# A change to a kernel

A Trainium2 kernel in raw Bass. Each change is traced through the code before it is run; then its result is given, and at the end why.

## The inputs

From the reference program:

~~~python
D_MODEL = 2048
BATCH = 1
SEQ = 256
DEPTH = 1
GRID_W = 64
CTX_LEN = 256
EPS = 1e-6
F32 = jnp.float32
SSD_D_INNER = 2048
SSD_HEADDIM = 64
SSD_HEADS = SSD_D_INNER // SSD_HEADDIM
SSD_GROUPS = 4
SSD_STATE = 128
SSD_CHUNK = 128
SSD_CONV = 5
SSD_GN = SSD_GROUPS * SSD_STATE
SSD_XBC = SSD_D_INNER + 2 * SSD_GN
HY_WIDTH = 2048
HY_ORDER = 2
HY_SHORT = 3
HY_EMB = 33
HY_BANDS = (HY_EMB - 1) // 2
HY_FILTER_HIDDEN = 64
HY_DECAY_TARGET = 1e-2
HY_FAST_DECAY_PCT = 0.3
HY_SLOW_DECAY_PCT = 1.5
N_BRANCH = 2
COL_Z = 0
COL_XBC = COL_Z + SSD_D_INNER
COL_DT = COL_XBC + SSD_XBC
COL_HY = COL_DT + 2 * SSD_HEADS
COL_GATE = COL_HY + (HY_ORDER + 1) * HY_WIDTH
IN_COLS = COL_GATE + N_BRANCH * D_MODEL
MOE_GROUPS = 4
MOE_PER_GROUP = 4
MOE_EXPERTS = MOE_GROUPS * MOE_PER_GROUP
MOE_HIDDEN = 512
MOE_TOPK = 2
kernel_name = 'hybrid_ssd_hyena_hmoe_dit_block'
~~~

The reference program's inputs, by name, type and shape:

~~~text
x: float32 [1, 256, 2048]
c: float32 [1, 2048]
ctx: float32 [1, 256, 2048]
c_ctx: float32 [2048]
ada_w: float32 [1, 2048, 12288]
ada_b: float32 [1, 12288]
norm1_g: float32 [1, 2048]
w_in: float32 [1, 2048, 15424]
ssd_conv_w: float32 [1, 5, 3072]
ssd_conv_b: float32 [1, 3072]
ssd_dt_bias: float32 [1, 2, 32]
ssd_a_log: float32 [1, 2, 32]
ssd_d: float32 [1, 32]
ssd_norm_g: float32 [1, 2048]
w_ssd_out: float32 [1, 2048, 2048]
hy_conv_w: float32 [1, 3, 6144]
hy_conv_b: float32 [1, 6144]
hy_f_w1: float32 [1, 33, 64]
hy_f_b1: float32 [1, 64]
hy_f_freq1: float32 [1, 64]
hy_f_w2: float32 [1, 64, 64]
hy_f_b2: float32 [1, 64]
hy_f_freq2: float32 [1, 64]
hy_f_w3: float32 [1, 64, 8192]
hy_bias: float32 [1, 2, 2048]
w_hy_out: float32 [1, 2048, 2048]
gate_b: float32 [1, 4096]
w_o: float32 [1, 2048, 2048]
norm2_g: float32 [1, 2048]
moe_w_rg: float32 [1, 2048, 4]
moe_b_rg: float32 [1, 4]
moe_w_re: float32 [1, 2048, 16]
moe_b_re: float32 [1, 16]
moe_w_gate: float32 [1, 16, 2048, 512]
moe_w_up: float32 [1, 16, 2048, 512]
moe_w_down: float32 [1, 16, 512, 2048]
final_g: float32 [2048]
~~~

## The kernel

This version passes the check below. Parts that the changes do not touch are left out, as marked.

~~~python
import math
from contextlib import ExitStack
import numpy as np
import concourse.bass as bass
from concourse import mybir
F32 = mybir.dt.float32
F32R = mybir.dt.float32r
ACT = mybir.ActivationFunctionType
ALU = mybir.AluOpType
AX_X = mybir.AxisListType.X
ds = bass.ds
P = 128
# ... lines 13 to 19 left out
HEADS, HDIM, GROUPS, STATE, CONV = 32, 64, 4, 128, 5
GH = HEADS // GROUPS
GC = GH * HDIM
# ... lines 23 to 48 left out
def shape_constants():
# ... lines 50 to 60 left out
    dec = np.stack([decay[o] for o in order], axis=1)
    dec[0, 3] = 0.0
# ... lines 63 to 69 left out
    fwd = np.stack([np.cos(even_re * at), np.cos(odd * at), np.sin(even_im * at), np.sin(odd * at)], axis=1)
# ... lines 71 to 78 left out
    return {"tri": as32(tri.transpose(1, 0, 2)), "feats": as32(feats.T), "decay": as32(dec),
            "fwd": as32(fwd), "spec": as32(spec), "idft": as32(inv),
            "slots": as32(np.tile(np.arange(P), (P, 1)))}
class Steps:
    def __init__(self, sem):
        self.sem, self.base, self.i, self.per, self.local = sem, 0, None, 0, 0
    def inc(self, ins):
        ins.then_inc(self.sem, 1)
        self.local += 1
        return self.at()
# ... lines 89 to 91 left out
    def own(self, eng, ins):
        eng.wait_ge(self.sem, self.inc(ins))
    def enter(self, i, per, start=0):
        self.base, self.local, self.i, self.per = self.base + self.local - start * per, 0, i, per
    def leave(self, end):
        assert self.local == self.per, (self.local, self.per)
        self.base, self.local, self.i = self.base + end * self.per, 0, None
# ... lines 99 to 147 left out
def build(nc, io, consts):
    ctx = ExitStack()
    with ctx:
        k = Box()
        addr = [(nc.sbuf_base + 63) // 64 * 64]
        end = nc.sbuf_usable_end
        def place(name, shape, dt=F32, at=None):
# ... lines 155 to 157 left out
            assert where + size <= end, (name, where + size - end)
# ... lines 159 to 170 left out
        k.own = Steps(sem("dve_own"))
        k.psum = [ctx.enter_context(nc.psum_tensor(f"bank{b}", [P, 512], F32)) for b in range(8)]
# ... lines 173 to 177 left out
        for part, name in enumerate(("h_hi", "h_lo")):
            start = k.where["h"][0] + part * 4 * 2 * KT * L
# ... lines 180 to 196 left out
        def ada_strips(pe, bank, j, w):
            kt = j // 2
            for n in range(2):
                strip = 2 * (j % 2) + n
                mm = pe.matmul(bank[32 * strip:32 * strip + 32, :], k.cpad[:, kt, :], w[:, 0, n * 512:(n + 1) * 512],
# ... lines 202 to 230 left out
        with nc.Block() as block:
# ... lines 232 to 265 left out
            def _(pe):
# ... lines 267 to 269 left out
                def ada(i, slabs):
                    for j in slabs:
                        st.wait_full(pe, i, 32, j)
                        ada_strips(pe, k.psum[i], j, st.slot(j, 1)).then_inc(s.raw_used, 1)
# ... lines 274 to 289 left out
                ada(0, range(16))
# ... lines 291 to 300 left out
                ada(0, range(16, 32))
# ... lines 302 to 306 left out
                for kt in range(KT):
                    ada(1, range(2 * kt, 2 * kt + 2))
# ... lines 309 to 313 left out
            def _(act):
# ... lines 315 to 320 left out
                for t in range(4):
                    if t:
                        act.wait_ge(own.sem, own.at())
                    own.inc(act.activation(junk[:], toks[:, t, :], ACT.Square,
# ... lines 325 to 342 left out
            def _(dve):
# ... lines 344 to 350 left out
                def sine_argument(bank, b, freq):
                    own.own(dve, dve.tensor_scalar(farg[:, 0, :], bank[:, 0:L], fvec[:, b:b + 1],
# ... lines 353 to 432 left out
        with nc.Block() as block:
# ... lines 434 to 598 left out
            def _(dve):
# ... lines 600 to 602 left out
                def conv(i, p, both):
# ... lines 604 to 609 left out
                    for c in range(2):
                        own.inc(dve.tensor_scalar(acc[:, c, 0:n], pad[:, c, 0:n], w(VEC_AT["ssd_conv_w"], c),
                                                  w(VEC_AT["ssd_conv_b"], c), ALU.mult, ALU.add))
                    for tap in range(1, CONV):
                        for c in range(2):
# ... lines 615 to 619 left out
                            own.inc(ins)
# ... lines 621 to 669 left out
                    dve.wait_ge(s.exps, 1)
                    own.own(dve, dve.tensor_tensor(ex[:, 2:6, :], ex[:, 2:6, :], dtr[:], ALU.mult))
                def body(i, first=False, last=False):
                    for j in range(4):
                        st.split_lo(dve, i, 8, j)
                        if first and j == 1:
                            step_lows()
                    if not first:
                        tokens(i - 1, 0)
                        conv(i - 1, 1, True)
                    else:
                        step_copy()
                    for j in range(4, 8):
                        st.split_lo(dve, i, 8, j)
                        if first and j == 5:
                            softplus()
                    if not first:
                        tokens(i - 1, 1)
                    conv(i, 0, not last)
                    if first:
                        decay_rest()
                body(0, first=True)
                with dve.Fori(1, 5) as i:
                    own.enter(i, 20, 1)
                    body(i)
                    own.leave(5)
                body(5, last=True)
                conv(5, 1, False)
        st.done += 48
        st.base += 48
        ch, cl = k.where["h_hi"][0] + 4 * KT * L, k.where["h_lo"][0] + 4 * KT * L
        k.y = place("y", [P, TT, D], at=ch)
        h0 = place("p3_h0", [P, 2, GC], at=cl)
        hin = place("p3_hin", [P, 2, GC], at=after("p3_h0"))
        cbm = place("p3_cbm", [P, TT, 2, P], at=after("p3_hin"))
        bg = place("p3_bg", [P, 4, P], at=after("p3_cbm"))
        spans0 = place("p3_spans0", [P, 2, 4, P], at=after("p3_bg"))
        hi0, lo0 = k.where["w_hi"][0], k.where["w_lo"][0]
        xsg = place("p3_xsg", [P, TT, GC], at=hi0)
        bgt = place("p3_bgt", [P, L], at=after("p3_xsg"))
        cgt = place("p3_cgt", [P, L], at=after("p3_bgt"))
        tmp = place("p3_tmp", [P, GC], at=after("p3_cgt"))
        dec = place("p3_dec", [P, 2, 4, P], at=after("p3_tmp"))
        mix = place("p3_mix", [P, 2, 2, 4, P], at=lo0)
        spans1 = place("p3_spans1", [P, 2, 4, P], at=after("p3_mix"))
        spans = [spans0, spans1]
        assert after("p3_dec") <= hi0 + 4 * 4 * SUB and after("p3_spans0") <= cl + 4 * KT * L
        xw = place("p3_xw", [P, 6, GC], at=after("wdt"))
        arow = place("p3_arow", [P, 512], at=hi0 + 3 * 4 * SUB)
        brow = place("p3_brow", [P, 512], at=after("p3_arow"))
        assert after("p3_brow") <= after("w_hi")
        s = Box()
        (s.ada_used, s.ada_row, s.ada_dma, s.ada_sum, s.ada_free, s.staged, s.cb, s.xw, s.states, s.hin, s.yoff, s.spans, s.spans_b,
         s.between, s.dec, s.mix, s.ydiag, s.ydone) = sems(
            "p3", "ada_used", "ada_row", "ada_dma", "ada_sum", "ada_free", "staged", "cb", "xw", "states", "hin", "yoff", "spans",
            "spans_b", "between", "dec", "mix", "ydiag", "ydone")
        ada_b = io["ada_b"][0:1, 2 * D:]
        ada_rows = nc.dram_tensor("ada_rows", (1, 4 * D), F32, kind="Internal").ap()
        k.ada_rows = ada_rows[0]
        with nc.Block() as block:
            @block.sync
            def _(sp):
                st.feed(sp, GROUPS, 32, lambda i, j: ada_src(i + 2, j), s.ada_used, lambda j: z_src(0, j))
            @block.gpsimd
            def _(pool):
                pool.memset(brow[:], 0.0).then_inc(s.ada_sum, 1)
                pool.wait_ge(s.ada_sum, 1)
                pool.sem_inc(s.ada_free, 1)
                with pool.Fori(0, GROUPS) as g:
                    pool.dma_start(brow[0:P:32, :], ada_b[:, ds(g * D, D)].rearrange("a (n c) -> (a n) c", n=4)
                                   ).then_inc(s.ada_dma, 16)
                    pool.wait_ge(s.ada_dma, g * 32 + 16)
                    pool.wait_ge(s.ada_row, g + 2)
                    pool.tensor_tensor(arow[:], arow[:], brow[:], ALU.add).then_inc(s.ada_sum, 1)
                    pool.wait_ge(s.ada_sum, g + 2)
                    pool.sem_inc(k.pool_turn, 1)
                    pool.dma_start(ada_rows[:, ds(g * D, D)].rearrange("a (n c) -> (a n) c", n=4), arow[0:P:32, :]
                                   ).then_inc(s.ada_dma, 16)
                    pool.wait_ge(s.ada_dma, g * 32 + 32)
                    pool.sem_inc(s.ada_free, 1)
# ... lines 750 to 768 stand in the diff
                            pe.matmul(k.psum[1 + d][:], bg[:, TT + t, :], xw[:, 2 * d + t, :],
# ... lines 770 to 782 stand in the diff
                        if z >= 2:
                            pe.wait_ge(s.dec, g * 4 + z - 1)
                        for h in range(4):
                            o = k.psum[2 + z % 2][:, h * P:(h + 1) * P]
                            pe.matmul(o, spans[z % 2][:, 0, h, :], k.upper, start=True, stop=False)
                            mm = pe.matmul(o, spans[z % 2][:, 1, h, :], k.lower, start=False, stop=True)
                        mm.then_inc(s.between, 1)
                    def within(z):
                        pe.wait_ge(s.mix, g * 4 + z + 1)
                        c, q = z // 2, z % 2
                        for h in range(4):
                            hh = (q * 4 + h) * HDIM
                            for d in range(2):
# ... lines 796 to 812 stand in the diff
                act.sem_inc(s.ada_row, 1)
                with act.Fori(0, GROUPS) as g:
                    act.wait_ge(s.ydone, g + 1)
                    act.activation(bgt[:], k.xbc_act[:, ds(g, 1), 0:L].rearrange("p a n -> p (a n)"), ACT.Copy)
                    act.activation(cgt[:], k.ct[:, ds(g, 1), :].rearrange("p a n -> p (a n)"),
                                   ACT.Copy).then_inc(s.staged, 1)
                    def spans_b(z):
                        if z >= 2:
                            act.wait_ge(s.between, g * 4 + z - 1)
                        for h in range(4):
                            col = 4 * (z % 2) + h + HEADS
                            ins = act.activation(spans[z % 2][:, 1, h, :], k.above, ACT.Copy,
                                                 scale=adr[:, z // 2, ds(g * GH + col, 1)])
                        ins.then_inc(s.spans_b, 1)
                    def decays(z):
                        act.wait_ge(s.between, g * 4 + z + 1)
                        if z >= 2:
                            act.wait_ge(s.mix, g * 4 + z - 1)
                        act.activation(dec[:, z % 2, :, :].rearrange("p h n -> p (h n)"), k.psum[2 + z % 2][:],
                                       ACT.Exp).then_inc(s.dec, 1)
                    spans_b(0)
                    spans_b(1)
                    decays(0)
                    spans_b(2)
                    decays(1)
                    spans_b(3)
                    decays(2)
                    decays(3)
                    act.wait_ge(s.ada_used, g * 32 + 32)
                    act.wait_ge(s.ada_free, g + 1)
                    act.activation(arow[:], k.psum[0][:], ACT.Copy).then_inc(s.ada_row, 1)
            @block.vector
            def _(dve):
                own = k.own
                dve.sem_inc(s.ydone, 1)
                def heads(table, n, col, g):
                    return table[:, n, ds(g * GH + col, GH)].unsqueeze(2).to_broadcast([P, GH, HDIM])
                def by_head(a):
                    return a.rearrange("p (h n) -> p h n", h=GH)
                with dve.Fori(0, GROUPS) as g:
                    own.enter(g, 27)
                    dve.tensor_copy(bg[:], k.xb[:, :, ds(g * STATE + D, STATE)])
                    dve.tensor_copy(xsg[:], k.xb[:, 0:TT, ds(g * GC, GC)]).then_inc(s.staged, 1)
                    for d in range(2):
                        for t in range(TT):
                            own.inc(dve.tensor_tensor(by_head(xw[:, 2 * d + t, :]),
                                                      by_head(k.xb[:, TT + t, ds(g * GC, GC)]),
                                                      heads(ex, 4 + t, HEADS * d, g), ALU.mult))
                    for d in range(2):
                        ins = dve.tensor_tensor(by_head(xw[:, 4 + d, :]), by_head(k.xb[:, d, ds(g * GC, GC)]),
                                                heads(ex, 2 + d, HEADS * d, g), ALU.mult)
                        if d == 0:
                            own.inc(ins)
                    ins.then_inc(s.xw, 1)
                    def spans_f(z):
                        if z >= 2:
                            dve.wait_ge(s.between, g * 4 + z - 1)
                        for h in range(4):
                            ins = dve.tensor_scalar(spans[z % 2][:, 0, h, :], k.below,
                                                    adr[:, z // 2, ds(g * GH + 4 * (z % 2) + h, 1)], None, ALU.mult)
                        ins.then_inc(s.spans, 1)
                    spans_f(0)
                    spans_f(1)
                    dve.wait_ge(s.cb, g + 1)
                    for c in range(TT):
                        for d, table in ((0, k.upper), (1, k.lower)):
                            own.inc(dve.tensor_tensor(cbm[:, c, d, :], k.psum[5][:, c * P:(c + 1) * P],
                                                      table, ALU.mult))
                    dve.wait_ge(s.states, g + 1)
                    for d in range(2):
                        own.inc(dve.tensor_copy(h0[:, d, :], k.psum[1 + d][:]))
                    for d in range(2):
                        dve.wait_ge(own.sem, own.at(1))
                        own.inc(dve.tensor_tensor(by_head(hin[:, d, :]), by_head(h0[:, d, :]),
                                                  heads(ex, 6 + d, HEADS * d, g), ALU.mult))
                    for d in range(2):
                        dve.wait_ge(own.sem, own.at(1))
                        own.inc(dve.tensor_tensor(hin[:, d, :], hin[:, d, :], k.psum[3 + d][:], ALU.add))
                    dve.wait_ge(own.sem, own.at())
                    dve.sem_inc(s.hin, 1)
                    def mixing(z):
                        dve.wait_ge(s.dec, g * 4 + z + 1)
                        if z >= 2:
                            dve.wait_ge(s.ydiag, g * 4 + z - 1)
                        for h in range(4):
                            for d in range(2):
                                ins = dve.scalar_tensor_tensor(
                                    out=mix[:, z % 2, d, h, :], in0=dec[:, z % 2, h, :],
                                    scalar=dtr[:, z // 2, ds(g * GH + HEADS * d + 4 * (z % 2) + h, 1)],
                                    in1=cbm[:, z // 2, d, :], op0=ALU.mult, op1=ALU.mult)
                        ins.then_inc(s.mix, 1)
                    mixing(0)
                    spans_f(2)
                    mixing(1)
                    spans_f(3)
                    dve.wait_ge(s.yoff, g + 1)
                    for c, fwd, bwd in ((0, 5, 6), (1, 7, 1)):
                        y = k.y[:, c, ds(g * GC, GC)]
                        own.inc(dve.tensor_tensor(by_head(y), by_head(k.psum[fwd][:]), heads(ex, c, 0, g), ALU.mult))
                        own.own(dve, dve.tensor_tensor(by_head(tmp[:]), by_head(k.psum[bwd][:]),
                                                       heads(ex, c, HEADS, g), ALU.mult))
                        own.own(dve, dve.tensor_tensor(y, y, tmp[:], ALU.add))
                        own.own(dve, dve.tensor_tensor(by_head(tmp[:]), by_head(xsg[:, c, :]), heads(bc, 4, 0, g),
                                                       ALU.mult))
                        own.own(dve, dve.tensor_tensor(y, y, tmp[:], ALU.add))
                    mixing(2)
                    mixing(3)
                    for c in range(TT):
                        y = k.y[:, c, ds(g * GC, GC)]
                        dve.wait_ge(s.ydiag, g * 4 + 2 * c + 2)
                        own.inc(dve.tensor_tensor(y, y, k.psum[4 + c][:], ALU.add))
                    dve.wait_ge(own.sem, own.at())
                    dve.sem_inc(s.ydone, 1)
                    own.leave(GROUPS)
        st.done += 128
        k.ys_hi = place("ys_hi", [P, KT, L], F32R, at=free)
        k.ys_lo = place("ys_lo", [P, KT, L], F32R, at=after("ys_hi"))
        low = after("ys_lo")
        gz = place("p4_gz", [P, TT, GC], at=low)
        sq = place("p4_sq", [P, GC], at=after("p4_gz"))
        full4 = place("p4_full", [P, 4, L], at=after("p4_sq"))
        nrm = place("p4_nrm", [P, 8], at=after("p4_full"))
        k.merged = place("merged", [P, KT, L], at=cl)
        z = Box()
        (z.gate, z.yz, z.sq, z.ms, z.root, z.scaled, z.turned, z.full, z.hi, z.lo, z.sig, z.kept, z.kept0) = sems(
            "p4", "gate", "yz", "sq", "ms", "root", "scaled", "turned", "full", "hi", "lo", "sig", "kept", "kept0")
        def gate_out_src(half, w_out):
            def src(i, j):
                if j < 4:
                    return w_in[:, 4 * j:4 * j + 4, ds(i * 256 + COL_GATE + half * D, 256)]
                return w_out[:, 4 * (j - 4):4 * (j - 4) + 4, ds(i * 256, 256)]
            return src
        w_ssd = wview(io["w_ssd_out"][0])
        def gate_src(g, q):
            return w_in[:, 4 * q:4 * q + 4, ds(g * 256 + COL_GATE, 256)]
        def ssd_out_src(b, q):
            return w_ssd[:, 4 * q:4 * q + 4, b * 256:(b + 1) * 256]
        def hy_src(j):
            i, part, b = j // 24, j % 24 // 8, j % 8
            return w_in[:, 4 * (b % 4):4 * (b % 4) + 4, ds(i * 512 + COL_HY + part * D + (b // 4) * 256, 256)]
        GATE0, OUT0, HY0, GATE1 = 32, 36, 68, 164
        def out_step(n):
            return ((0, 0), (0, 1), (0, 2), (1, 0), (1, 1), (1, 2), (0, 3), (1, 3))[n] if n < 8 else (n // 4, n % 4)
        def branch_src(i, n):
            if n < GATE0:
                return z_src(n // 8, n % 8)
            if n < OUT0:
                return gate_src(0, n - GATE0)
            if n < HY0:
                return ssd_out_src(*out_step(n - OUT0))
            if n < GATE1:
                return hy_src(n - HY0)
            return gate_src(1 + (n - GATE1) // 4, n % 4)
        hyo_src = gate_out_src(1, wview(io["w_hy_out"][0]))
        fwd = place("p6_fwd", [P, 4, P], at=ch)
        spec = place("p6_spec", [P, 4, P], at=after("p6_fwd"))
        idft = place("p6_idft", [P, 4, L], at=after("p6_spec"))
        decay = place("p6_decay", [P, 4, 512], at=after("p6_idft"))
        assert after("p6_decay") <= ch + 4 * KT * L
        brow = place("p6_brow", [1, 512], at=k.where["tri"][0] + 4 * P)
        w3 = place("p6_w3", [P, 512], at=k.where["cpad"][0])
        pad = place("p6_pad", [P, 2, XPAD], at=low)
        v = place("p6_v", [P, 4, L], at=after("p6_pad"))
        x1 = place("p6_x1", [P, 4, L], at=after("p6_v"))
        x2 = place("p6_x2", [P, 4, L], at=after("p6_x1"))
        fold = place("p6_fold", [P, 4, 2, P], at=after("p6_x2"))
        tok = place("p6_tok", [P, 2, 512], at=after("p6_fold"))
        hs = place("p6_hs", [P, 4, 512], at=after("p6_tok"))
        ktab = place("p6_ktab", [P, 4, 512], at=after("p6_hs"))
        s = Box()
        (s.zeroed, s.tables, s.w3, s.decay, s.padded, s.summed, s.conved, s.folded, s.turned,
         s.tcopied, s.hgen, s.hmul, s.nabs, s.nadd, s.nsum, s.bfly, s.kmm, s.kcopy, s.umm, s.prod, s.vmm,
         s.z2, s.full, s.hi, s.merged, s.pool) = sems(
            "p6", "zeroed", "tables", "w3", "decay", "padded", "summed", "conved", "folded",
            "turned", "tcopied", "hgen", "hmul", "nabs", "nadd", "nsum", "bfly", "kmm", "kcopy", "umm", "prod",
            "vmm", "z2", "full", "hi", "merged", "pool")
        w3_d = io["hy_f_w3"][0].rearrange("f (o b n) -> f o b n", o=2, b=2)
        LEAD = (CONV - HY_SHORT) // 2
        NB = 31
        def lanes(i):
            return 6 if i < 4 else 7
        with nc.Block() as block:
            @block.sync
            def _(sp):
                st.feed(sp, 1, 192, branch_src, st.lo_ready, lambda j: hyo_src(0, j))
            @block.gpsimd
            def _(pool):
                pool.wait_ge(z.lo, GROUPS)
                pool.memset(pad[:], 0.0).then_inc(s.zeroed, 1)
                def load_filter(n):
                    if n:
                        pool.wait_ge(s.bfly, n)
                    o = n % 2
                    cols = slice((n // 2) * 512, (n // 2) * 512 + 512)
# ... lines 1007 to 1031 left out
                pool.dma_start(fwd[:], consts["fwd"]).then_inc(s.tables, 16)
# ... lines 1033 to 1047 left out
            def _(pe):
# ... lines 1049 to 1104 left out
                def project(b):
# ... lines 1106 to 1109 left out
                    for q in range(4):
                        j = HY0 + 4 * b + q
                        pe.wait_ge(st.lo_ready, j + 1 + st.base)
                        for c in range(2):
                            bank = k.psum[2 * (b % 2) + c]
                            for kk in range(4 if b < 24 else 0):
                                kt = 4 * q + kk
                                cols = slice(c * P, (c + 1) * P)
                                mm = pe.matmul(bank[:], st.hi(j, 4)[:, kk, cols], h_both[:, :, 0, kt, :],
                                               start=(kt == 0), stop=False)
                                mm = pe.matmul(bank[:, 0:L], st.lo(j, 4)[:, kk, cols], k.h_hi[:, 0, kt, :],
# ... lines 1121 to 1154 left out
                def turn(n):
# ... lines 1156 to 1158 left out
                    for part in range(2):
                        for c in range(4):
                            tr = pe.transpose(k.psum[4 + part][:, c * P:(c + 1) * P], fold[:, c, part, :], k.ident)
                    tr.then_inc(s.turned, 1)
                def forward(n):
                    pe.wait_ge(s.tcopied, n + 1)
                    pe.wait_ge(s.kcopy, 4 * n + 4)
                    for m in range(4):
                        mm = pe.matmul(k.psum[4 + m][:], fwd[:, m, :], tok[:, m // 2, :], start=True, stop=True)
# ... lines 1168 to 1199 left out
            def _(act):
# ... lines 1201 to 1276 left out
                def keep_turned(n):
# ... lines 1278 to 1280 left out
                    for part in range(2):
                        ins = act.activation(tok[:, part, :], k.psum[4 + part][:], ACT.Copy)
# ... lines 1283 to 1312 left out
            def _(dve):
# ... lines 1314 to 1361 left out
                def conv(b):
                    i, part, half = b // 6, b % 6 // 2, b % 2
# ... lines 1364 to 1369 left out
                    if i and part == 0:
                        dve.wait_ge(s.folded, 2 * i - 1)
                    if i and part == 1:
                        dve.wait_ge(s.folded, 2 * i)
                    if i and part == 2:
                        dve.wait_ge(s.hi, i)
                    tile = i * 4 + part * KT + 2 * half
                    dst = (v, x1, x2)[part]
# ... lines 1378 to 1383 left out
                    for c in range(2):
                        own.inc(dve.tensor_scalar(out[c], tap(c, 0), w("hy_conv_w", c), w("hy_conv_b", c),
                                                  ALU.mult, ALU.add))
                    for t in (1, 2):
                        for c in range(2):
# ... lines 1389 to 1391 left out
                            if t == 1:
                                own.inc(ins)
# ... lines 1394 to 1410 left out
                def taps(n):
                    dve.wait_ge(s.nsum, n + 1)
                    own.inc(dve.tensor_tensor(brow[:], brow[:], k.psum[6][0:1, :], ALU.mult))
                    at = 40 + 4 * (n % 2)
                    own.inc(dve.reciprocal(k.small[:, at:at + 4], k.psum[7][:, 0:4]))
                    dve.wait_ge(own.sem, own.at())
                    own.own(dve, dve.tensor_tensor(hs[0:1, 0, :], hs[0:1, 0, :], brow[:], ALU.add))
                    own.inc(dve.tensor_tensor(ktab[:, 0:2, :], hs[:, 0::2, :], hs[:, 1::2, :], ALU.add))
# ... lines 1419 to 1421 left out
                def product(n):
# ... lines 1423 to 1428 left out
                    own.inc(dve.tensor_tensor(yim[0], im[0], kim[0], ALU.mult))
                    own.inc(dve.tensor_tensor(yre[0], re[0], kre[0], ALU.mult))
                    own.inc(dve.tensor_tensor(yre[1], re[1], kre[1], ALU.mult))
                    own.inc(dve.tensor_tensor(tb, im[1], kim[1], ALU.mult))
                    own.inc(dve.tensor_tensor(ta[0:R], re[0][0:R], kim[0][0:R], ALU.mult))
                    own.inc(dve.tensor_tensor(yim[1], re[1], kim[1], ALU.mult))
                    dve.wait_ge(own.sem, own.at(4))
                    own.inc(dve.tensor_tensor(yre[0][0:R], yre[0][0:R], yim[0][0:R], ALU.subtract))
                    dve.wait_ge(own.sem, own.at(3))
                    own.inc(dve.tensor_tensor(yre[1], yre[1], tb, ALU.subtract))
                    dve.wait_ge(own.sem, own.at(1))
                    own.inc(dve.tensor_tensor(yim[0][0:R], im[0][0:R], kre[0][0:R], ALU.mult))
                    dve.wait_ge(own.sem, own.at(1))
                    own.inc(dve.tensor_tensor(tb, im[1], kre[1], ALU.mult))
                    dve.wait_ge(own.sem, own.at(1))
                    own.inc(dve.tensor_tensor(yim[0][0:R], yim[0][0:R], ta[0:R], ALU.add))
                    dve.wait_ge(own.sem, own.at(1))
                    own.inc(dve.tensor_tensor(yim[1], yim[1], tb, ALU.add))
# ... lines 1447 to 1491 left out
        hh = k.where["h_hi"][0]
        mt_lo_at, gt1_at = hh, hh + 4 * KT * L
        gt1 = place("gt1", [P, D], at=hh)
# ... lines 1495 to 1532 left out
        first = nc.alloc_sbuf_tensor_at("first", [P, MG], mybir.dt.int32, offset=after("halves8"))
# ... lines 1534 to 1537 left out
        squares = place("squares", [P, TT, D], at=hh)
# ... lines 1539 to 1604 left out
        with nc.Block() as block:
# ... lines 1606 to 1646 left out
            def _(pe):
# ... lines 1648 to 1751 left out
                def project(e, slab, q, bank):
                    n = slab(e, q)
                    pe.wait_ge(st.lo_ready, n + 1 + st.base)
                    for kk in range(2):
                        kt = 2 * q + kk
                        w = (st.hi(n, 2)[:, kk, :], st.lo(n, 2)[:, kk, :])
                        if little(e):
                            mm = mm2(k.psum[bank][:], lt[:, kt, :], w, kt == 0, kt == KT - 1)
                            continue
                        for t in range(tiles_of(e)):
                            mm = mm3(pe, k.psum[bank + t][:], acts(e, kt, t), w, kt == 0, kt == KT - 1)
                    mm.then_inc(st.w_used, 1)
                def fold(bank, a):
                    for ft in range(4):
                        mm = pe.matmul(k.psum[bank][:, ft * SM:(ft + 1) * SM], sg[:, a, ft * P:(ft + 1) * P], halves8[:],
# ... lines 1767 to 2004 left out
            def _(dve):
# ... lines 2006 to 2228 left out
                def add_up(e, n):
# ... lines 2230 to 2238 left out
                    else:
                        for t in range(TT):
                            bank = k.psum[4 + 2 * (n % 2) + t]
                            if e:
                                ins = dve.tensor_tensor(k.macc[:, t, cols], bank[:], k.macc[:, t, cols], ALU.add)
                            else:
                                ins = dve.tensor_copy(k.macc[:, t, cols], bank[:])
# ... lines 2246 to 2361 left out
~~~

## The check

Each version is built for the chip and then run in the instruction-level simulator with its race detector on. The run must end, and the outputs must be finite and agree with the reference within bounds. A version can fail by a data race, a semaphore race, a deadlock, NaN or inf, wrong values, a read of memory that it has not written, or a refusal by the build. The simulator fills memory that was never written with NaN and refuses most reads of bytes that still belong to an earlier tile.

## Change 1, to the kernel above

~~~diff
--- before.py
+++ after.py
@@ -750,19 +750,19 @@
             @block.tensor
             def _(pe):
                 with pe.Fori(0, GROUPS) as g:
-                    def ada(part):
-                        if part == 0:
+                    def ada(first, end):
+                        if first == 0:
                             pe.wait_ge(s.ada_row, g + 1)
-                        for j in range(4 * part, 4 * part + 4):
+                        for j in range(2 * first, 2 * end):
                             st.wait_full(pe, g, 32, j)
                             ada_strips(pe, k.psum[0], j, st.slot(j, 1)).then_inc(s.ada_used, 1)
+                    ada(0, 2)
                     pe.wait_ge(s.staged, g * 2 + 2)
                     for c in range(TT):
                         mm = pe.matmul(k.psum[5][:, c * P:(c + 1) * P], bgt[:, c * P:(c + 1) * P],
                                        cgt[:, c * P:(c + 1) * P], start=True, stop=True)
                     mm.then_inc(s.cb, 1)
-                    ada(0)
-                    ada(1)
+                    ada(2, 4)
                     pe.wait_ge(s.xw, g + 1)
                     for d in range(2):
                         for t in range(TT):
@@ -770,13 +770,6 @@
                                       start=(t == 0), stop=(t == TT - 1))
                     pe.matmul(k.psum[3][:], bg[:, 0, :], xw[:, 4, :], start=True, stop=True)
                     pe.matmul(k.psum[4][:], bg[:, 1, :], xw[:, 5, :], start=True, stop=True).then_inc(s.states, 1)
-                    ada(2)
-                    ada(3)
-                    pe.wait_ge(s.hin, g + 1)
-                    for bank, c, state in ((5, 0, h0[:, 0, :]), (6, 0, hin[:, 1, :]), (7, 1, hin[:, 0, :]),
-                                           (1, 1, h0[:, 1, :])):
-                        mm = pe.matmul(k.psum[bank][:], cgt[:, c * P:(c + 1) * P], state, start=True, stop=True)
-                    mm.then_inc(s.yoff, 1)
                     def between(z):
                         pe.wait_ge(s.spans, g * 4 + z + 1)
                         pe.wait_ge(s.spans_b, g * 4 + z + 1)
@@ -796,17 +789,27 @@
                                 mm = pe.matmul(k.psum[4 + c][:, hh:hh + HDIM], mix[:, z % 2, d, h, :],
                                                xsg[:, c, hh:hh + HDIM], start=(d == 0), stop=(d == 1))
                         mm.then_inc(s.ydiag, 1)
+                    def carried():
+                        pe.wait_ge(s.hin, g + 1)
+                        for bank, c, state in ((5, 0, h0[:, 0, :]), (6, 0, hin[:, 1, :]), (7, 1, hin[:, 0, :]),
+                                               (1, 1, h0[:, 1, :])):
+                            mm = pe.matmul(k.psum[bank][:], cgt[:, c * P:(c + 1) * P], state, start=True, stop=True)
+                        mm.then_inc(s.yoff, 1)
                     between(0)
+                    ada(4, 5)
                     between(1)
-                    ada(4)
+                    ada(5, 6)
+                    carried()
+                    ada(6, 8)
                     within(0)
                     between(2)
-                    ada(5)
+                    ada(8, 10)
                     within(1)
+                    ada(10, 11)
                     between(3)
-                    ada(6)
+                    ada(11, 13)
                     within(2)
-                    ada(7)
+                    ada(13, 16)
                     within(3)
             @block.scalar
             def _(act):
~~~

### Trace

1. Hunks in order.
 - Hunk 1: `ada(part)` becomes `ada(first, end)` over `range(2 * first, 2 * end)`. It touches bank 0, the weight slots and `s.ada_used`. `ada(0, 2)` now precedes the `s.staged` wait, and `ada(2, 4)` follows the `cb` matmuls (bank 5).
 - Hunk 2: after the state matmuls (banks 1, 2, 3, 4), `ada(2)`, `ada(3)`, the `s.hin` wait and the four matmuls into banks 5, 6, 7, 1 with `s.yoff` are removed.
 - Hunk 3: those lines return as `carried()`, called after `between(0)`, `ada(4, 5)`, `between(1)`, `ada(5, 6)`. The remaining `ada` calls are spread among `within` and `between`.

2. Slab coverage. The calls give j = 0..3, 4..7, 8..9, 10..11, 12..15, 16..19, 20..21, 22..25, 26..31. That is 32 slabs, in order, each once. `s.ada_used` rises by 32 per group, which matches ACT's `act.wait_ge(s.ada_used, g * 32 + 32)` and the feed's 32 per group. The count closes.

3. Does the earlier `ada(0, 2)` overwrite bank 0 while ACT still reads it? `if first == 0: pe.wait_ge(s.ada_row, g + 1)` still guards j = 0. For g = 0 the value 1 comes from `act.sem_inc(s.ada_row, 1)`. For g = 1 the value 2 comes from the ACT copy of bank 0 in group 0. The guard moved together with the first slab, so bank 0 is safe.

4. Could the early `ada` create a cycle? For g = 1 PE now needs `ada_row` 2 before `cb`. ACT makes it after `ada_used` 32 and `s.ada_free` 1. Pool raises `ada_free` to 1 before its loop, so g = 0 closes at once. For g = 1 ACT needs `ada_free` 2, which follows the second DMA of Pool's trip 0, and that trip needs `ada_row` 2, already made by ACT at the end of group 0. Nothing there depends on PE's `cb` of group 1. No cycle appears.

5. The `cb` matmuls write bank 5. DVE's last reader of the previous group is the add from `k.psum[4 + c]` with c = 1, before `dve.sem_inc(s.ydone, 1)`. ACT stages only after `act.wait_ge(s.ydone, g + 1)`, and PE waits `s.staged` at `g * 2 + 2`, one increment from DVE and one from ACT. Bank 5 is safe.

6. State matmuls, g = 0. `k.psum[1 + d]` gives banks 1 and 2, then banks 3 and 4, with `.then_inc(s.states, 1)` on the last. In later groups they wait `s.xw`, which DVE issues after `mixing(3)` of the previous group, and that waited for `s.dec` at the last exponentials. The earlier reads of banks 2 and 3 by ACT are therefore over.

7. Who reads banks 1 to 4 after `s.states`? On DVE, `h0[:, d, :]` is copied from `k.psum[1 + d][:]`, so d = 1 reads bank 2. Then `hin[:, d, :]` is added to `k.psum[3 + d][:]`, so d = 0 reads bank 3 and d = 1 reads bank 4. Only after these come `dve.wait_ge(own.sem, own.at())` and `dve.sem_inc(s.hin, 1)`. `s.hin` is thus the signal that banks 1 to 4 have been emptied.

8. What does PE do next in the new order? `between(0)` has `o = k.psum[2 + z % 2][:, h * P:(h + 1) * P]`, which is bank 2 for z = 0, all 512 columns over h = 0..3, with `start=True`. Before the change, the `s.hin` wait stood in front of it. Now it stands in `carried()`, behind both `between(0)` and `between(1)`.

9. Does another wait in `between(0)` order it behind the bank 2 copy? For g = 0, z = 0 the waits are `s.spans >= 1` and `s.spans_b >= 1`; the `s.dec` wait applies only for `z >= 2`.
 - `s.spans` reaches 1 at the end of `spans_f(0)` and 2 at the end of `spans_f(1)`. In DVE program order both stand ahead of `dve.wait_ge(s.cb, g + 1)`, of the `cbm` products and of `dve.wait_ge(s.states, g + 1)`. They say nothing about the copy.
 - `s.spans_b` comes from ACT, after `s.ydone` at g + 1 and the staging copies. ACT has seen nothing of DVE's `h0` copy of this group.
 - The intervening `ada` calls wait only on weight slots and stand after `between(0)`.
 So no chain runs from the DVE read of bank 2 to the PE write of bank 2.

10. Timing by hand for g = 0. DVE can be waiting on `s.states` with `spans` already at 2. PE finishes the bank 4 matmul and raises `s.states` to 1, and its next instructions are the `between(0)` matmuls into bank 2. DVE first copies bank 1 and then bank 2, while PE writes bank 2 at once. The DVE read of the backward state and the PE overwrite are unordered. The Trainium skill (PSUM page) says a TensorE write and a VectorE read on one bank and quadrant at once raise a collision, with colliding reads returning wrong data. Each access here covers all 128 partitions, so every quadrant is shared.

11. The same question for `between(1)`. It writes bank 3 after `s.spans >= 2` and `s.spans_b >= 2`, both available early. DVE reads bank 3 in the `hin` addition, behind two copies and two products. Only `ada(4, 5)` lies between, and it waits for weight slabs, not for DVE's reads. This is a second unordered pair.

12. A third pair follows. `decays(0)` on ACT reads bank 2 after `s.between` 1, and nothing holds it apart from DVE's copy of bank 2. If the copy comes late, `h0[:, 1, :]` holds decay sums, not states.

13. `carried()` itself writes banks 5, 6, 7, 1 behind `s.hin`. The `cbm` reads of bank 5 and the `h0` copy of bank 1 precede that signal. `within(0)` writes bank 4 after `carried()` in PE order, so after the `hin` add of bank 4. These close.

14. Deadlock check of the rest. DVE needs `cb` and `states`, both issued before `between(0)`. `spans_f(2)` needs `between` at g*4+1, and `mixing(0)` needs `dec` at g*4+1, which follows `between(0)`. DVE's `yoff` wait comes after `spans_f(3)`, which needs `between` at g*4+2; PE gives `between(1)` and then `yoff`. `within(0)` needs `mix` at g*4+1, made before DVE's `yoff` wait. The chain ends. Semaphore counts per group are unchanged.

15. Ranking. The missing order on bank 2 exists in every group and is met in the first, directly after the state matmuls. Bank 3 and the ACT read follow. Wrong values could result, but the race detector should meet the unordered accesses first. The forecast is a data race on PSUM bank 2 between PE's `between(0)` and DVE's `h0` copy.

Verdict before the run: it fails with a data race (chance of passing: 3 in 100).

### Result

The version failed with a data race.

~~~text
PsumBankConflict: PSUM bank conflict (core 0): DVE READ(bank2) and the earlier PE WRITE(bank2) both use PSUM bank 2, partitions 0-31, and nothing orders them: the earlier instruction is PE instruction #1531 and engine DVE is only synchronized with PE instructions through #1523.
Prior Instruction I-2836 :  PE Matmult out=[dt.float32@bank2_set+384:[[512, 128], [1, 128]]] in=[dt.float32@tri_53_set+256:[[768, 128], [1, 128]], dt.float32@p3_spans0_2385_set+896:[[1024, 128], [1, 128]]] start_tensor_calc=False stop_tensor_calc=True tile_size=(128, 128) tile_position=(0, 0)  update:S[p3_between]++1
Current Instruction I-3315 : DVE TensorCopy out=[dt.float32@p3_h0_2381_set+512:[[1024, 128], [1, 512]]] in=[dt.float32@bank2_set:[[512, 128], [1, 512]]]  update:S[dve_own]++1
Prior Instruction Traceback:
  File 
~~~

## Trying a fix

Steps 9 to 11 found this: PE #1531 ends `between(0)` on bank 2; DVE, synchronized through #1523, still has its `h0` copy to read. Banks 2 and 3 must hold no states. Banks 6 and 7 stand idle until `carried()`, so moving states keeps the early `between` calls.

~~~diff
--- before.py
+++ after.py
@@ -767,7 +767,7 @@
                     for d in range(2):
                         for t in range(TT):
-                            pe.matmul(k.psum[1 + d][:], bg[:, TT + t, :], xw[:, 2 * d + t, :],
+                            pe.matmul(k.psum[6 + d][:], bg[:, TT + t, :], xw[:, 2 * d + t, :],
                                       start=(t == 0), stop=(t == TT - 1))
-                    pe.matmul(k.psum[3][:], bg[:, 0, :], xw[:, 4, :], start=True, stop=True)
+                    pe.matmul(k.psum[1][:], bg[:, 0, :], xw[:, 4, :], start=True, stop=True)
                     pe.matmul(k.psum[4][:], bg[:, 1, :], xw[:, 5, :], start=True, stop=True).then_inc(s.states, 1)
                     def between(z):
@@ -884,5 +884,5 @@
                     dve.wait_ge(s.states, g + 1)
                     for d in range(2):
-                        own.inc(dve.tensor_copy(h0[:, d, :], k.psum[1 + d][:]))
+                        own.inc(dve.tensor_copy(h0[:, d, :], k.psum[6 + d][:]))
                     for d in range(2):
                         dve.wait_ge(own.sem, own.at(1))
@@ -891,5 +891,5 @@
                     for d in range(2):
                         dve.wait_ge(own.sem, own.at(1))
-                        own.inc(dve.tensor_tensor(hin[:, d, :], hin[:, d, :], k.psum[3 + d][:], ALU.add))
+                        own.inc(dve.tensor_tensor(hin[:, d, :], hin[:, d, :], k.psum[1 + 3 * d][:], ALU.add))
                     dve.wait_ge(own.sem, own.at())
                     dve.sem_inc(s.hin, 1)
~~~

States now use banks 6, 7, 1 and 4, whose readers all finish before `s.hin`; `carried()` and `within(0)` overwrite them after it. Banks 2 and 3 belong to `between` alone, whose previous ACT reads are ordered through `s.dec`, `mixing(3)` and the next `s.spans`. The previous group's reads of banks 6, 7 and 1 precede `s.xw`. No count changes. The remaining risk is a hidden fault in the new PE order, which the recounted waits make unlikely. Chance of passing: 91 in 100.

The patched version passed the check.

The run confirms that the moved state banks cure the fault under the check; the patched version was not run on a chip. The four lines passed together, so none is proven alone. That the readers finish before `s.hin` rests on the count that `own.at()` gives, and its body is among the lines left out. The early `between` calls stay and no wait is added. "Banks 2 and 3 must hold no states" is too strong: a further DVE signal after its reads of banks 2 and 3, awaited by `between(0)` and `between(1)`, would also order them.

## Why change 1 failed

A wait on an in-order queue holds back every later instruction, also those that do not name its semaphore. Before the change `pe.wait_ge(s.hin, g + 1)` stood ahead of `between(0)` and so covered its bank. The rule comes from the code's order. A chip could be harmed too: besides the collision of step 10, the state could be overwritten before it is read (not run).

The trace in hindsight. The forecast before the run was right. Steps 7 to 9 decided it, and the message confirms step 10's pair. Recounted, the slabs are 4 + 4 + 2 + 2 + 4 + 4 + 2 + 4 + 6 = 32, as step 2 needs. Step 11's bank 3 pair and step 12's ACT read of bank 2 were not reported. The patched version has neither, because the states are no longer in banks 2 and 3. Step 12's decay sums in `h0[:, 1, :]` would come from PE's overwrite in `between(0)`, not from the ACT read beside which the step puts them. The step left out the matching pair of `decays(1)` and the `hin` addition on bank 3, gone there as well. The passing run supports steps 2 to 5 and 14, whose slab calls, waits and order it keeps.

To carry over. When a block that begins with a wait is moved later on an in-order queue, list every instruction it used to precede and check whether that wait was the only order for the bytes or the PSUM bank that it touches. Here the rule comes from the code's banks and waits, the PSUM page and the message.
